# Layer-0 post-norm residual updates: the last two channel tiles shared out to ScalarE and GpSimd, with new semaphores and a scratch tile

A Trainium2 kernel in raw Bass, reviewed for correctness before it was run.

## The reference

~~~python
import jax, jax.numpy as jnp
from jax import lax
import numpy as np
D_MODEL = 1024
BATCH = 1
SEQ = 256
DEPTH = 2
GRID_W = 64
CTX_LEN = 256
HEAD_DIM = 64
BRANCH_W = 512
N_BRANCH = 3
A_HEADS = 8
A_KV_HEADS = 2
A_GROUP = A_HEADS // A_KV_HEADS
WINDOW = 128
A_KV_W = A_KV_HEADS * HEAD_DIM
CONV_K = 3
NA_HEADS = 8
NA_ROWS_MAX = 8
NA_COLS = 16
ROPE_BASE = 10000.0
IN_SIZES = (BRANCH_W, A_KV_W, A_KV_W, BRANCH_W, BRANCH_W, BRANCH_W, BRANCH_W, BRANCH_W, BRANCH_W, N_BRANCH * D_MODEL)
IN_COLS = sum(IN_SIZES)
FFN_DENSE = 2816
N_EXPERTS = 8
TOP_K = 2
FFN_EXPERT = 3584
MOE_BLOCK = 128
N_DENSE = (DEPTH + 1) // 2
N_MOE = DEPTH // 2
RMS_EPS = 1e-6
kernel_name = "hybrid_gated_window_conv_natten_moe_dit"
def rmsnorm(x, g):
    xf = x.astype(jnp.float32)
    y = xf * lax.rsqrt(jnp.mean(xf * xf, axis=-1, keepdims=True) + RMS_EPS)
    return (y * g.astype(jnp.float32)).astype(x.dtype)
def modulate(h, shift, scale):
    return h * (1 + scale) + shift
def split_cols(z):
    parts, off = [], 0
    for n in IN_SIZES:
        parts.append(z[..., off:off + n])
        off += n
    return parts
def to_heads(t, n_heads):
    return t.reshape(t.shape[0], t.shape[1], n_heads, HEAD_DIM)
def axial_rope_tables(n_tokens, dtype):
    pos = jnp.arange(n_tokens)
    row = (pos // GRID_W).astype(jnp.float32)
    col = (pos % GRID_W).astype(jnp.float32)
    half = HEAD_DIM // 2
    inv = 1.0 / (ROPE_BASE ** (jnp.arange(0, half, 2, dtype=jnp.float32) / half))
    ar = row[:, None] * inv[None]
    ac = col[:, None] * inv[None]
    ang = jnp.concatenate([ar, ar, ac, ac], axis=-1)[:, None, :]
    return jnp.cos(ang).astype(dtype), jnp.sin(ang).astype(dtype)
def axial_rope(t, cos, sin):
    half, quarter = HEAD_DIM // 2, HEAD_DIM // 4
    def rot(u):
        return jnp.concatenate([-u[..., quarter:], u[..., :quarter]], axis=-1)
    rotated = jnp.concatenate([rot(t[..., :half]), rot(t[..., half:])], axis=-1)
    return t * cos + rotated * sin
def joint_softmax(parts, sink=None):
    m = parts[0].max(axis=-1, keepdims=True)
    for s in parts[1:]:
        m = jnp.maximum(m, s.max(axis=-1, keepdims=True))
    if sink is not None:
        m = jnp.maximum(m, sink)
    es = [jnp.exp(s - m) for s in parts]
    den = es[0].sum(axis=-1, keepdims=True)
    for e in es[1:]:
        den = den + e.sum(axis=-1, keepdims=True)
    if sink is not None:
        den = den + jnp.exp(sink - m)
    return [e / den for e in es]
def window_gqa(q, k, v, kc, vc, sink):
    b, s = q.shape[:2]
    nb = s // WINDOW
    scale = HEAD_DIM ** -0.5
    qb = q.reshape(b, nb, WINDOW, A_KV_HEADS, A_GROUP, HEAD_DIM)
    def band(t):
        tp = jnp.pad(t.reshape(b, nb, WINDOW, A_KV_HEADS, HEAD_DIM), ((0, 0), (1, 1), (0, 0), (0, 0), (0, 0)))
        return jnp.concatenate([tp[:, :-2], tp[:, 1:-1], tp[:, 2:]], axis=2)
    kb, vb = band(k), band(v)
    qpos = jnp.arange(s).reshape(nb, WINDOW)
    kpos = (jnp.arange(nb)[:, None] - 1) * WINDOW + jnp.arange(3 * WINDOW)[None]
    valid = ((jnp.abs(qpos[:, :, None] - kpos[:, None, :]) <= WINDOW)
             & (kpos[:, None, :] >= 0) & (kpos[:, None, :] < s))
    s_win = jnp.einsum('bnqkgd,bnjkd->bnkgqj', qb, kb, preferred_element_type=jnp.float32) * scale
    s_win = jnp.where(valid[None, :, None, None], s_win, -jnp.inf)
    s_ctx = jnp.einsum('bnqkgd,bjkd->bnkgqj', qb, kc, preferred_element_type=jnp.float32) * scale
    sk = sink.astype(jnp.float32).reshape(A_KV_HEADS, A_GROUP)[:, :, None, None]
    p_win, p_ctx = joint_softmax([s_win, s_ctx], sk)
    o = (jnp.einsum('bnkgqj,bnjkd->bnqkgd', p_win.astype(vb.dtype), vb)
         + jnp.einsum('bnkgqj,bjkd->bnqkgd', p_ctx.astype(vc.dtype), vc))
    return o.reshape(b, s, A_HEADS * HEAD_DIM)
def context_gqa(q, k, v, sink):
    b, n = q.shape[:2]
    qg = q.reshape(b, n, A_KV_HEADS, A_GROUP, HEAD_DIM)
    s = jnp.einsum('blkgd,bjkd->bkglj', qg, k, preferred_element_type=jnp.float32) * HEAD_DIM ** -0.5
    sk = sink.astype(jnp.float32).reshape(A_KV_HEADS, A_GROUP)[:, :, None, None]
    (p,) = joint_softmax([s], sk)
    o = jnp.einsum('bkglj,bjkd->blkgd', p.astype(v.dtype), v)
    return o.reshape(b, n, A_HEADS * HEAD_DIM)
def short_conv(x_in, gate_b, gate_c, w):
    u = gate_c * x_in
    v = lax.conv_general_dilated(u, w[:, None, :].astype(u.dtype), window_strides=(1,),
                                 padding=((CONV_K // 2, CONV_K // 2),),
                                 dimension_numbers=('NWC', 'WIO', 'NWC'),
                                 feature_group_count=u.shape[-1])
    return gate_b * v
def neighbourhood_attn(q, k, v, kc, vc, rpb):
    b, s = q.shape[:2]
    rows = s // GRID_W
    kr = min(NA_ROWS_MAX, rows)
    kcn = NA_COLS
    scale = HEAD_DIM ** -0.5
    qg = q.reshape(b, rows, GRID_W, NA_HEADS, HEAD_DIM)
    kg = k.reshape(b, rows, GRID_W, NA_HEADS, HEAD_DIM)
    vg = v.reshape(b, rows, GRID_W, NA_HEADS, HEAD_DIM)
    r = jnp.arange(rows)
    row_idx = jnp.clip(r - kr // 2, 0, rows - kr)[:, None] + jnp.arange(kr)[None]
    k_rows = kg[:, row_idx]
    v_rows = vg[:, row_idx]
    col = jnp.arange(GRID_W)
    col_start = jnp.clip(col - kcn // 2, 0, GRID_W - kcn)
    col_ok = (col[None, :] >= col_start[:, None]) & (col[None, :] < col_start[:, None] + kcn)
    dr = row_idx - r[:, None] + NA_ROWS_MAX - 1
    dc = jnp.clip(col[None, :] - col[:, None], -(kcn - 1), kcn - 1) + kcn - 1
    bias = rpb.astype(jnp.float32)[:, dr[:, None, :, None], dc[None, :, None, :]]
    bias = jnp.where(col_ok[None, None, :, None, :], bias, -jnp.inf).transpose(1, 0, 2, 3, 4)
    s_nb = jnp.einsum('brqhd,brkjhd->brhqkj', qg, k_rows, preferred_element_type=jnp.float32) * scale + bias[None]
    s_nb = s_nb.reshape(b, rows, NA_HEADS, GRID_W, kr * GRID_W)
    s_ctx = jnp.einsum('brqhd,bjhd->brhqj', qg, kc, preferred_element_type=jnp.float32) * scale
    p_nb, p_ctx = joint_softmax([s_nb, s_ctx])
    p_nb = p_nb.reshape(b, rows, NA_HEADS, GRID_W, kr, GRID_W)
    o = (jnp.einsum('brhqkj,brkjhd->brqhd', p_nb.astype(v_rows.dtype), v_rows)
         + jnp.einsum('brhqj,bjhd->brqhd', p_ctx.astype(vc.dtype), vc))
    return o.reshape(b, s, NA_HEADS * HEAD_DIM)
def context_mha(q, k, v):
    s = jnp.einsum('blhd,bjhd->bhlj', q, k, preferred_element_type=jnp.float32) * HEAD_DIM ** -0.5
    (p,) = joint_softmax([s])
    o = jnp.einsum('bhlj,bjhd->blhd', p.astype(v.dtype), v)
    return o.reshape(q.shape[0], q.shape[1], NA_HEADS * HEAD_DIM)
def branch_merge(o_a, o_b, o_c, gate_pre, b_gate, w_branch, w_out):
    o = jnp.stack([o_a, o_b, o_c], axis=-2)
    proj = jnp.einsum('bnrc,rcd->bnrd', o, w_branch)
    g = jax.nn.sigmoid(gate_pre.reshape(*gate_pre.shape[:-1], N_BRANCH, D_MODEL) + b_gate.reshape(N_BRANCH, D_MODEL))
    return jnp.sum(g * proj, axis=-2) @ w_out
def mixer_sublayer(hx, hc, cos, sin, w_in, b_gate, sink, conv_w, rpb, w_branch, w_out, with_ctx_out):
    qa, ka, va, ux, gbx, gcx, qn, kn, vn, gx = split_cols(hx @ w_in)
    qa_c, ka_c, va_c, uc, gbc, gcc, qn_c, kn_c, vn_c, gc = split_cols(hc @ w_in)
    ka_c, va_c = to_heads(ka_c, A_KV_HEADS), to_heads(va_c, A_KV_HEADS)
    kn_c, vn_c = to_heads(kn_c, NA_HEADS), to_heads(vn_c, NA_HEADS)
    o_a = window_gqa(axial_rope(to_heads(qa, A_HEADS), cos, sin), axial_rope(to_heads(ka, A_KV_HEADS), cos, sin),
                     to_heads(va, A_KV_HEADS), ka_c, va_c, sink)
    o_b = short_conv(ux, gbx, gcx, conv_w)
    o_c = neighbourhood_attn(to_heads(qn, NA_HEADS), to_heads(kn, NA_HEADS), to_heads(vn, NA_HEADS), kn_c, vn_c, rpb)
    y_x = branch_merge(o_a, o_b, o_c, gx, b_gate, w_branch, w_out)
    if not with_ctx_out:
        return y_x, None
    o_a_c = context_gqa(to_heads(qa_c, A_HEADS), ka_c, va_c, sink)
    o_b_c = short_conv(uc, gbc, gcc, conv_w)
    o_c_c = context_mha(to_heads(qn_c, NA_HEADS), kn_c, vn_c)
    y_c = branch_merge(o_a_c, o_b_c, o_c_c, gc, b_gate, w_branch, w_out)
    return y_x, y_c
def swiglu(h, w_gu, w_dn):
    g, u = jnp.split(h @ w_gu, 2, axis=-1)
    return (jax.nn.silu(g) * u) @ w_dn
def moe_swiglu(xt, w_router, b_router, w_gu, w_dn):
    t = xt.shape[0]
    logits = (xt @ w_router).astype(jnp.float32) + b_router.astype(jnp.float32)
    top_v, top_e = lax.top_k(logits, TOP_K)
    gates = jax.nn.softmax(top_v, axis=-1)
    n_assign = t * TOP_K
    e_flat = top_e.reshape(-1)
    tok_flat = jnp.repeat(jnp.arange(t, dtype=jnp.int32), TOP_K)
    g_flat = gates.reshape(-1)
    order = jnp.argsort(e_flat)
    e_s, tok_s, g_s = e_flat[order], tok_flat[order], g_flat[order]
    counts = jnp.bincount(e_flat, length=N_EXPERTS)
    padded = (counts + MOE_BLOCK - 1) // MOE_BLOCK * MOE_BLOCK
    start = jnp.cumsum(counts) - counts
    ends = jnp.cumsum(padded)
    pstart = ends - padded
    dest = pstart[e_s] + jnp.arange(n_assign) - start[e_s]
    n_blocks = -(-n_assign // MOE_BLOCK) + N_EXPERTS
    n_rows = n_blocks * MOE_BLOCK
    row_tok = jnp.full((n_rows,), t, jnp.int32).at[dest].set(tok_s)
    row_gate = jnp.zeros((n_rows,), jnp.float32).at[dest].set(g_s)
    block_e = jnp.clip(jnp.searchsorted(ends, jnp.arange(n_blocks) * MOE_BLOCK, side='right'), 0, N_EXPERTS - 1)
    x_pad = jnp.concatenate([xt, jnp.zeros((1, xt.shape[1]), xt.dtype)], axis=0)
    xb = x_pad[row_tok].reshape(n_blocks, MOE_BLOCK, xt.shape[1])
    def expert_block(args):
        xblk, e = args
        g, u = jnp.split(xblk @ w_gu[e], 2, axis=-1)
        return (jax.nn.silu(g) * u) @ w_dn[e]
    yb = lax.map(expert_block, (xb, block_e)).reshape(n_rows, xt.shape[1])
    yb = yb * row_gate[:, None].astype(yb.dtype)
    return jnp.zeros((t + 1, xt.shape[1]), yb.dtype).at[row_tok].add(yb)[:t]
def channel_mixer(h, layer, w_gu_dense, w_dn_dense, w_router, b_router, w_gu_moe, w_dn_moe):
    if layer % 2 == 0:
        return swiglu(h, w_gu_dense[layer // 2], w_dn_dense[layer // 2])
    b, n, d = h.shape
    i = layer // 2
    return moe_swiglu(h.reshape(b * n, d), w_router[i], b_router[i], w_gu_moe[i], w_dn_moe[i]).reshape(b, n, d)
def setup_inputs(seed: int = 0) -> dict:
    key = jax.random.key(seed)
    ks = jax.random.split(key, 24)
    D = D_MODEL
    def nrm(k, shape, s):
        return jax.random.normal(k, shape, jnp.float32) * s
    return {
        "x": nrm(ks[0], (BATCH, SEQ, D), 1.0),
        "c": nrm(ks[1], (BATCH, D), 1.0),
        "ctx": nrm(ks[2], (BATCH, CTX_LEN, D), 1.0),
        "c_ctx": nrm(ks[3], (D,), 1.0),
        "w_ada": nrm(ks[4], (DEPTH, D, 6 * D), 0.5 * D ** -0.5),
        "b_ada": nrm(ks[5], (DEPTH, 6 * D), 0.02),
        "g_pre_mix": 1.0 + nrm(ks[6], (DEPTH, D), 0.02),
        "g_post_mix": 1.0 + nrm(ks[7], (DEPTH, D), 0.02),
        "g_pre_ffn": 1.0 + nrm(ks[8], (DEPTH, D), 0.02),
        "g_post_ffn": 1.0 + nrm(ks[9], (DEPTH, D), 0.02),
        "w_in": nrm(ks[10], (DEPTH, D, IN_COLS), D ** -0.5),
        "b_gate": nrm(ks[11], (DEPTH, N_BRANCH * D), 0.02),
        "sink": nrm(ks[12], (DEPTH, A_HEADS), 0.5),
        "conv_w": nrm(ks[13], (DEPTH, CONV_K, BRANCH_W), CONV_K ** -0.5),
        "rpb": nrm(ks[14], (DEPTH, NA_HEADS, 2 * NA_ROWS_MAX - 1, 2 * NA_COLS - 1), 0.1),
        "w_branch": nrm(ks[15], (DEPTH, N_BRANCH, BRANCH_W, D), BRANCH_W ** -0.5),
        "w_out": nrm(ks[16], (DEPTH, D, D), D ** -0.5),
        "w_gu_dense": nrm(ks[17], (N_DENSE, D, 2 * FFN_DENSE), D ** -0.5),
        "w_dn_dense": nrm(ks[18], (N_DENSE, FFN_DENSE, D), FFN_DENSE ** -0.5),
        "w_router": nrm(ks[19], (N_MOE, D, N_EXPERTS), D ** -0.5),
        "b_router": nrm(ks[20], (N_MOE, N_EXPERTS), 0.01),
        "w_gu_moe": nrm(ks[21], (N_MOE, N_EXPERTS, D, 2 * FFN_EXPERT), D ** -0.5),
        "w_dn_moe": nrm(ks[22], (N_MOE, N_EXPERTS, FFN_EXPERT, D), FFN_EXPERT ** -0.5),
    }
def reference(x, c, ctx, c_ctx, w_ada, b_ada, g_pre_mix, g_post_mix, g_pre_ffn, g_post_ffn, w_in, b_gate,
              sink, conv_w, rpb, w_branch, w_out, w_gu_dense, w_dn_dense, w_router, b_router, w_gu_moe, w_dn_moe):
    cos, sin = axial_rope_tables(x.shape[1], x.dtype)
    h_ctx = ctx
    for l in range(DEPTH):
        update_ctx = l < DEPTH - 1
        mod_x = (jax.nn.silu(c) @ w_ada[l] + b_ada[l])[:, None, :]
        mod_c = jax.nn.silu(c_ctx) @ w_ada[l] + b_ada[l]
        sh1, sc1, gt1, sh2, sc2, gt2 = jnp.split(mod_x, 6, axis=-1)
        csh1, csc1, cgt1, csh2, csc2, cgt2 = jnp.split(mod_c, 6, axis=-1)
        hx = modulate(rmsnorm(x, g_pre_mix[l]), sh1, sc1)
        hc = modulate(rmsnorm(h_ctx, g_pre_mix[l]), csh1, csc1)
        y_x, y_c = mixer_sublayer(hx, hc, cos, sin, w_in[l], b_gate[l], sink[l], conv_w[l], rpb[l],
                                  w_branch[l], w_out[l], update_ctx)
        x = x + gt1 * rmsnorm(y_x, g_post_mix[l])
        hx = modulate(rmsnorm(x, g_pre_ffn[l]), sh2, sc2)
        x = x + gt2 * rmsnorm(channel_mixer(hx, l, w_gu_dense, w_dn_dense, w_router, b_router, w_gu_moe, w_dn_moe), g_post_ffn[l])
        if update_ctx:
            h_ctx = h_ctx + cgt1 * rmsnorm(y_c, g_post_mix[l])
            hc = modulate(rmsnorm(h_ctx, g_pre_ffn[l]), csh2, csc2)
            h_ctx = h_ctx + cgt2 * rmsnorm(channel_mixer(hc, l, w_gu_dense, w_dn_dense, w_router, b_router, w_gu_moe, w_dn_moe), g_post_ffn[l])
    return x
_drawn_inputs = setup_inputs
def setup_inputs(seed=0):
    import zlib
    import numpy as np
    out = dict(_drawn_inputs(seed))
    spreads = {}
    factors = {'g_post_mix': 2.933,
     'g_post_ffn': 6.484,
     'b_gate': 3.424,
     'sink': 8.0,
     'rpb': 8.0,
     'b_router': 3.46}
    for name, (base, spread) in spreads.items():
        noise = np.random.default_rng([zlib.crc32(name.encode()), seed]).standard_normal(out[name].shape)
        drawn = base * np.exp(spread * noise) if base else spread * noise
        out[name] = __import__('jax').numpy.asarray(drawn.astype(out[name].dtype))
    for name, factor in factors.items():
        out[name] = (out[name] * factor).astype(out[name].dtype)
    return out
~~~

## The kernel before

This version passed the check below.

Parts that the change does not touch are left out, as marked.

~~~python
import numpy as np
import concourse.bass as bass
from concourse import mybir
from contextlib import ExitStack
F32 = mybir.dt.float32
F32R = mybir.dt.float32r
I32 = mybir.dt.int32
ALU = mybir.AluOpType
ACT = mybir.ActivationFunctionType
AX = mybir.AxisListType
P = 128
D = 1024
KT = D // P
SEQ = 256
TOK = 512
HD = 64
BW = 512
BT = BW // P
DEPTH = 2
WINDOW = 128
GRID_W = 64
NA_COLS = 16
RPB_R, RPB_C = 15, 31
FFN_D = 2816
FFN_E = 3584
NE = 8
EPS = 1e-6
BIG = 1e30
F_HALF = (12, 10)
CAP = 96
TG = CAP // 32
GU_GROUPS = FFN_E // 512
GU_SLABS = 4 * GU_GROUPS
FE_T = FFN_E // P
DN_SLABS = FE_T // 2
JOB_SLABS = GU_SLABS + DN_SLABS
RAW_E = 14
MAX_JOBS = max(sum(-(-n // CAP) for n in ([256] * a + [193] * b + [97] * c + [max(0, 512 - 256 * a - 193 * b - 97 * c)]))
               + NE - 1 - a - b - c for a in range(3) for b in range(3) for c in range(6) if 256 * a + 193 * b + 97 * c <= 512)
N_LIST = MAX_JOBS + 1
MIN_JOBS = NE
V_GPRE, V_GPOST, V_GPREF, V_GPOSTF, V_BGATE, V_BADA, V_CONV, V_SINK = 0, 8, 16, 24, 32, 56, 104, 116
V_ALL = 124
# ... lines 44 to 96 left out
ADA_SLABS = 24
ADA_FIRST = 8
ADA_FFN = sum(F_HALF)
ADA_MIXER = [(0, s) for s in range(ADA_FIRST, ADA_SLABS)] + [(1, s) for s in range(ADA_SLABS - ADA_FFN)]
ADA_ORDER = [s for i in range(ADA_FIRST // 2) for s in (i, ADA_FIRST // 2 + i)]
ADA_BESIDE_A = 8
PLANS = [mixer_plan(ADA_MIXER), mixer_plan([])]
DN_STAGE = KT
# ... lines 105 to 111 left out
def build_program(nc, a, out):
    ctx = ExitStack()
    with ctx:
        def sb(name, shape, dt=F32):
            return ctx.enter_context(nc.sbuf_tensor(name, shape, dt))
        def sem(name):
            return ctx.enter_context(nc.semaphore(name))
        raw = sb("raw", [P, 2, 2048])
        dense = ExitStack()
        opr = dense.enter_context(nc.sbuf_tensor("opr", [P, 12288], F32R))
        hx = dense.enter_context(nc.sbuf_tensor("hx", [P, 2, KT, TOK], F32R))
        wsp = dense.enter_context(nc.sbuf_tensor("wsp", [P, 4, 2, 1024], F32R))
        dense.close()
        slabs = sb("slabs", [P, RAW_E, 2048])
        slab_e = [slabs[:, n, :] for n in [4, 5, 6, 7, 8, 9, 10, 11, 12, 13, 0, 1, 2, 3]]
        xm = sb("xm", [P, 2, KT, SEQ])
        M = sb("M", [P, 14336])
        def view(t, at, *shape):
# ... lines 130 to 133 left out
            if len(shape) == 3:
                v = v.rearrange("p (a b c) -> p a b c", b=shape[1], c=shape[2])
            return v
        o_br = [view(opr, 4096 * r, 2, BT, TOK) for r in range(3)]
        m_sp = view(opr, 0, 2, KT, TOK)
        hF = view(opr, 0, 2, 12, TOK)
        qa = view(M, 0, BT, TOK)
        ka = view(M, 2048, TOK)
        V = view(M, 2560, 4, P + BW)
        qn = view(M, 5120, BT, TOK)
        kn = view(M, 7168, BT, TOK)
        cv = view(M, 5120, BT, TOK)
        cu = view(M, 7168, 2, TOK)
        ob = view(M, 8192, 2, TOK)
        vat = view(M, 8192, TOK)
        y = view(M, 5120, KT, TOK)
        bias = view(M, 9216, 2, 2, 256)
        hf2 = view(M, 9216, 2, TOK)
        pr = view(M, 10240, 2, TOK)
        sq = view(M, 10240, 2, TOK)
        c32 = view(M, 12288, KT, 32)
        sq4 = view(M, 9216, 4, TOK)
        adr_s, adr_a, adr_c, adr_f = (view(M, c, 2, 256) for c in (0, 9216, 2048, 4096))
        ada_s = [view(M, 512 + 2048 * j, 2048) for j in range(4)]
        ada_a = [xm[:, h, :, :].rearrange("p a b -> p (a b)") for h in range(2)]
        ada_c = view(M, 0, 2048)
        ada_f = [view(M, 2048 * j, 2048) for j in range(2)]
        def ada_rows(n):
            return (adr_a if n < ADA_BESIDE_A else adr_c)[:, n % 2, :]
        prT = view(M, 11264, 2, 4, P)
        rs = view(M, 11264, TOK)
        sd = view(M, 11776, TOK)
        gt = view(M, 12800, 2, TOK)
        gt3 = view(M, 12800, 3, TOK)
# ... lines 168 to 199 left out
        mod = sb("mod", [P, 2, 6, KT, 2])
        am = sb("am", [P, 4, KT, 2])
        bgh = sb("bgh", [P, 24])
        st = sb("st", [P, 4, 5])
        wr = sb("wr", [P, KT, NE])
        br = sb("br", [P, NE])
# ... lines 206 to 208 left out
        xs = nc.dram_tensor("moe_rows", (MAX_JOBS + 1, CAP, D), F32).ap()
        ys = nc.dram_tensor("moe_out", (MAX_JOBS, TG, 32, D), F32).ap()
        pp = [ctx.enter_context(nc.psum_tensor(f"pp{i}", [P, 512], F32)) for i in range(2)]
        S = [ctx.enter_context(nc.psum_tensor(f"S{i}", [P, 512], F32)) for i in range(2)]
        T = [ctx.enter_context(nc.psum_tensor(f"T{i}", [P, 512], F32)) for i in range(2)]
        O = [ctx.enter_context(nc.psum_tensor(f"O{i}", [P, 512], F32)) for i in range(2)]
        cols_bank = T + O
        raw_full = [sem(f"raw_full{i}") for i in range(2)]
        ada_full, first_mod = [sem(f"ada_full{j}") for j in range(4)], sem("first_mod")
        hi_done, lo_done = sem("hi_done"), sem("lo_done")
        tile_done = sem("tile_done")
        taken = [sem(f"taken{i}") for i in range(2)]
        consts_in, vec_in = sem("consts_in"), sem("vec_in")
        x_in, x_back, rc_in = [sem("x_in0"), sem("x_in1")], sem("x_back"), sem("rc_in")
        c_ready, eps_ready = sem("c_ready"), sem("eps_ready")
        row_copied, cols_done, mod_ready = sem("row_copied"), sem("cols_done"), sem("mod_ready")
        sq_done, sum_done, sd_done = sem("sq_done"), sem("sum_done"), sem("sd_done")
        sq_added = sem("sq_added")
        scaled, affine, h_split = sem("scaled"), sem("affine"), sem("h_split")
        x_upd = sem("x_upd")
        ob_split, m_split = sem("ob_split"), sem("m_split")
        scores_done, pre_done, exp_done = sem("scores_done"), sem("pre_done"), sem("exp_done")
        probs_done, pT_done, pT_copied, pv_done = sem("probs_done"), sem("pT_done"), sem("pT_copied"), sem("pv_done")
        o_hi, o_split = sem("o_hi"), sem("o_split")
        bias_in, bias_ready = [sem("bias_in0"), sem("bias_in1")], sem("bias_ready")
        silu_done, gu_taken, hF_done = sem("silu_done"), sem("gu_taken"), sem("hF_done")
        act_self, dve_self, pool_self = sem("act_self"), sem("dve_self"), sem("pool_self")
        rt_pe, rt_act, rt_dve, routed, ht_copied = sem("rt_pe"), sem("rt_act"), sem("rt_dve"), sem("routed"), sem("ht_copied")
        zeroed, zero_out, pos_ready, xs_in, x_full, y_out = (sem(n) for n in ("zeroed", "zero_out", "pos_ready", "xs_in", "x_full", "y_out"))
        rows_back = [[sem(f"rows_back{c}{n}") for n in range(2)] for c in range(2)]
        ys_ready = sem("ys_ready")
        f_y, f_tok, f_sq, f_sum, f_sd, f_diag, f_t = (sem(n) for n in ("f_y", "f_tok", "f_sq", "f_sum", "f_sd", "f_diag", "f_t"))
        y_bank = [S + T, pp + O]
        og_ready, og_T, og_copied = sem("og_ready"), sem("og_T"), sem("og_copied")
# ... lines 243 to 279 left out
        N_SLABS = len(order)
        N_UNITS = units()
# ... lines 282 to 334 left out
        T_DENSE, USE_DENSE = t, list(use)
# ... lines 336 to 396 left out
        def _(sp):
# ... lines 398 to 415 left out
            for k in (0, KT // 2):
                sp.dma_start(xm[:, :, k:k + KT // 2, :], a["x_both"][:, :, k:k + KT // 2, :]).then_inc(x_in[k // 4], 16)
            for j in range(4):
                load_ada(j)
# ... lines 420 to 432 left out
            def expert_slab(e, i, r):
                sp.dma_start(slab_e[i % RAW_E], a["w_moe"][bass.ds(e * JOB_SLABS + r, 1), :, :]
                             .rearrange("a p n -> (a p) n")).then_inc(e_raw[i % RAW_E], 16)
            sp.wait_ge(tile_done, step_of[1, "br", (2, KT - 1)]["t"])
            for i in range(6):
                expert_slab(0, i, i)
# ... lines 439 to 462 left out
            for k in (0, KT // 2):
                sp.wait_ge(x_upd, 8 * 3 + k + KT // 2)
                sp.dma_start(out[:, k:k + KT // 2, :], xm[:, 0, k:k + KT // 2, :]).then_inc(out_done, 16)
            sp.wait_ge(out_done, 32)
        @block.gpsimd
        def _(pool):
            own = Own(pool, pool_self)
            pool.memset(eps[:], EPS).then_inc(eps_ready, 1)
            pool.memset(mean[:], 1.0 / D).then_inc(eps_ready, 1)
            own.link(pool.memset(sel[:], 0.0))
            for n in range(3):
                own.link(pool.affine_select(out=sel[:], in_=sel[:], compare_op=ALU.not_equal, fill=1.0,
                                            base=-32 * n, pattern=[[-1, 2]], channel_multiplier=1))
            pool.affine_select(out=sel[:], in_=sel[:], compare_op=ALU.not_equal, fill=1.0,
                               base=-96, pattern=[[-1, 2]], channel_multiplier=1).then_inc(eps_ready, 1)
            def mask_bias(l, head):
                pool.wait_ge(bias_in[head % 2], 16 * (4 * l + head // 2 + 1))
                bv = bias[:, head % 2, :, :].rearrange("p a (b c) -> p (a b) c", c=GRID_W)
                cm = cmask[:].rearrange("p (a c) -> p a c", a=1).to_broadcast([P, 8, GRID_W])
                pool.tensor_tensor(bv, bv, cm, ALU.add).then_inc(bias_ready, 1)
                pool.wait_ge(bias_ready, head_base[l, 1] + head + 1)
            for head in range(8):
                mask_bias(0, head)
            pool.wait_ge(x_upd, 8)
            pool.memset(zero, 0.0).then_inc(zeroed, 1)
            pool.wait_ge(zeroed, 1)
            for j in range(MAX_JOBS + 1):
                pool.dma_start(xs[j], zero[0:CAP, :]).then_inc(zero_out, 16)
            for j in range(MAX_JOBS):
                pool.dma_start(ys[j].rearrange("g p n -> (g p) n"), zero[0:CAP, :]).then_inc(zero_out, 16)
            for head in range(8):
                mask_bias(1, head)
            xs_rows, ys_rows = xs.rearrange("a p n -> (a p) n"), ys.rearrange("a g p n -> (a g p) n")
            pool.wait_ge(zero_out, 16 * (2 * MAX_JOBS + 1))
            pool.wait_ge(pos_ready, 1)
            pool.wait_ge(ht_copied, 4)
            for c in range(2):
                for n in range(2):
                    pool.indirect_dma_start(out=xs_rows, out_offset=bass.IndirectOffsetOnAxis(ap=posi[:, 2 * c + n:2 * c + n + 1], axis=0),
                                            in_=ht[:, n, :], in_offset=None).then_inc(xs_in, 16)
            pool.wait_ge(ys_ready, 1)
            for n in range(2):
                for c in range(2):
                    pool.indirect_dma_start(out=back[c][n], out_offset=None, in_=ys_rows,
                                            in_offset=bass.IndirectOffsetOnAxis(ap=posi[:, 2 * c + n:2 * c + n + 1], axis=0)
                                            ).then_inc(rows_back[c][n], 16)
        @block.scalar
        def _(act):
            own = Own(act, act_self)
            nxt = [0]
            def split_hi(slot, rslot, half, w, gval, tdep):
                if half == 0:
                    act.wait_ge(raw_full[rslot], gval)
                if tdep is not None:
                    act.wait_ge(tile_done, tdep)
                act.activation(wsp[:, slot, 0, 0:w], raw[:, rslot, half * w:half * w + w], ACT.Copy
                               ).then_inc(hi_done, 1)
            def split_to(u, row=None):
                while nxt[0] <= u and nxt[0] < N_UNITS and (row is None or ready(nxt[0], row)):
                    n = nxt[0]
                    split_hi(n % 4, n // 2 % 2, n % 2, width[n], 16 * (n // 4 + 1), last_use[n - 4] if n >= 4 else None)
# ... lines 524 to 526 left out
                    split_to(nxt[0] + 1)
                    return
                for h in range(2):
                    u = u0 + 2 * (s + 1) + h
                    td = t0 + 6 * i + (-1, 1)[s] + h if gated else t0 + 4 * i + 2 * s - 1 + h
                    split_hi(u % 4, u // 2 % 2, h, w, 16 * (u // 4 + 1) + 16 * i, td)
                if last:
                    nxt[0] += 2
            def use_table(func):
                act.activation(tab[:], eps[0:1, :], func)
            act.wait_ge(vec_in, 32)
            act.activation(cf[:], cc[:], ACT.Tanh, scale=0.5).then_inc(c_ready, 1)
            def norm_root(n, N):
                act.wait_ge(sum_done, 8 * (n + 1))
                act.activation(sd[:, 0:N], O[1][:, 0:N], ACT.Sqrt, bias=eps[:]).then_inc(sd_done, 1)
            def square(src, n, k, N):
                if n in (1, 3, 5) and k >= 2:
                    act.wait_ge(sq_added, 7 * (n // 2) + k - 1)
                elif n:
                    act.wait_ge(sum_done, 8 * n + k - 1)
                elif k >= 4:
                    act.wait_ge(sum_done, k - 3)
                dst = sq[:, k % 2, 0:N] if n else sq4[:, k % 4, 0:N]
                if len(src.shape) == 3:
                    dst = dst.rearrange("p (a b) -> p a b", b=SEQ)
                act.activation(dst, src, ACT.Square).then_inc(sq_done, 1)
            def start():
                act.wait_ge(eps_ready, 3)
                use_table(ACT.Sqrt)
                for k in range(KT):
                    act.wait_ge(x_in[k // 4], 16)
                    square(xm[:, :, k, :], 0, k, TOK)
                norm_root(0, TOK)
                def rows(i):
                    for j in (2 * i, 2 * i + 1):
                        act.wait_ge(tile_done, j + 1)
                        act.activation(adr_s[:, j % 2, :], S[j % 2][:, 0:256], ACT.Copy).then_inc(row_copied, 1)
                rows(0)
                for i in range(ADA_FIRST // 2):
# ... lines 566 to 570 left out
                    if i == 1:
                        split_to(1)
                act.wait_ge(mod_ready, 1)
                use_table(ACT.Exp)
            def affine_step(n, l, which, N, k):
                act.wait_ge(scaled, 8 * (n // 2) + k + 1)
                for s in range(N // SEQ):
                    c = slice(SEQ * s, SEQ * s + SEQ)
                    dst = hfa[:, k, :] if n == 6 else hx[:, 0, k, c]
                    act.activation(dst, gt[:, k % 2, c], ACT.Identity, bias=mod[:, l, 3 * which, k, s:s + 1]
                                   ).then_inc(affine, 1)
            def prenorm(n, l, which, N, hcount):
                for k in range(KT):
                    act.wait_ge(x_upd, 8 * hcount[0] + k + 1)
                    square(xm[:, :, k, :] if N == TOK else xm[:, 0, k, :], n, k, N)
                norm_root(n, N)
                act.wait_ge(mod_ready, (1, 2, 3, 3)[n // 2])
                for k in range(KT):
                    affine_step(n, l, which, N, k)
# ... lines 590 to 592 left out
            def attn(l, b, s):
                units = attn_units(l)
                nqt = (TOK if l == 0 else SEQ) // P
                for half in range(2):
                    n = 2 * (s - 1) + half
                    if 0 <= n < len(units):
# ... lines 599 to 603 left out
                        act.activation(prT[:, half, 0:kts, :], T[half][:, 0:kts * P].rearrange("p (a b) -> p a b", b=P),
                                       ACT.Copy).then_inc(pT_copied, 1)
                for half in range(2):
                    n = 2 * s + half
                    if n < len(units):
                        tt, qt, _ = units[n]
                        w = unit_base[l, b] + n
                        N = TOK if qt < 2 else SEQ
# ... lines 612 to 622 left out
                if 0 <= 2 * (s - 3) < len(units) and units[2 * (s - 3)][1] == nqt - 1:
                    tt = units[2 * (s - 3)][0]
                    ot = otile_base[l, b] + tt
                    act.wait_ge(pv_done, unit_base[l, b] + 2 * (s - 3) + 2)
                    act.activation(o_br[2 * b][:, 0, tt, 0:nqt * P], O[ot % 2][:, 0:nqt * P], ACT.Copy).then_inc(o_hi, 1)
            def mixer(l, nn, hcount):
                nq = TOK if l == 0 else SEQ
                for row in mixer_steps[l]:
# ... lines 631 to 635 left out
                    src = pp[bank]
                    def take(dst, s=None, scale=1.0, func=ACT.Copy, **kw):
                        act.wait_ge(tile_done, row["t"])
                        act.activation(dst, s if s is not None else src[:, 0:nq], func, scale=scale, **kw
                                       ).then_inc(taken[bank], 1)
                    if what == "ada":
                        n = ADA_MIXER.index(i)
                        if n >= 2:
                            act.wait_ge(tile_done, step_of[l, "ada_t", ADA_MIXER[n - 2]]["t"])
                        take(ada_rows(n), src[:, 0:256])
                    elif what == "ka":
# ... lines 647 to 653 left out
                    elif what == "qn":
                        if i == 0:
                            act.wait_ge(ob_split, 4 * (l + 1))
                        take(qn[:, i, 0:nq], scale=HD ** -0.5)
                    elif what == "kn":
                        take(kn[:, i, :], src[:, :])
                    elif what == "vn":
                        s, tp = i
                        if i == (1, 0):
                            act.wait_ge(h_split, 8 * (2 * l + 1))
                            if l == 0:
                                wait_taken(act, step_of[0, "ada_t", ADA_MIXER[ADA_BESIDE_A - 1]])
                            load_bias(l, 0)
                            load_bias(l, 1)
                        take(V[:, 2 * tp:2 * tp + 2, P + 256 * s:P + 256 * s + 256],
                             src[:, :].rearrange("p (a b) -> p a b", b=256))
                    elif what == "ux":
                        if i >= 2:
                            wait_taken(act, step_of[l, "gc", i - 2])
                        take(gt[:, i % 2, 0:nq])
                    elif what == "gx":
                        r, n = i
                        if n >= 2 or r:
                            wait_taken(act, step_of[l, "br", (r, n - 2) if n >= 2 else (r - 1, n + 6)])
                        take(gt[:, n % 2, 0:nq], func=ACT.Tanh, scale=0.5, bias=bgh[:, 8 * r + n:8 * r + n + 1])
                    elif what == "wout":
                        act.wait_ge(tile_done, row["t"])
                        if i == 0:
                            use_table(ACT.Sqrt)
                        if i == 0 and l == 0:
                            act.wait_ge(m_split, 8)
                            act.dma_start(xm[:], a["x_both"]).then_inc(x_back, 16)
                        square(src[:, 0:nq], nn, i, nq)
                        act.activation(y[:, i, 0:nq], src[:, 0:nq], ACT.Copy).then_inc(taken[bank], 1)
                    if what in ("ada", "br") or (l == 1 and what == "gx"):
                        split_to(N_UNITS, row)
                norm_root(nn, nq)
            def ffn():
                for h in range(2):
                    u0, t0, nF = u_gu[h], t_gu[h], F_HALF[h]
                    split_to(u0 + 1)
                    n = nF // 2
                    nxt[0] = u0 + 4 * (n - 1) + 2
                    def body(i, last):
                        for s in range(2):
                            stage_ahead(u0, True, t0, 1024, i, s, last)
                            act.wait_ge(tile_done, t0 + 6 * i + 3 * s + 1)
                            act.activation(gt[:, s, :], S[s][:, :], ACT.Silu).then_inc(silu_done, 1)
                            act.wait_ge(tile_done, t0 + 6 * i + 3 * s + 3)
                            act.activation(adr_f[:, s, :], pp[s][:, 0:256], ACT.Copy).then_inc(taken[s], 1)
                    body.own_per = 0
                    loop(act, n, body)
                    u0, t0 = u_dn[h], t_dn[h]
                    w = nF * P // 2
                    if h == 0:
# ... lines 709 to 711 left out
                        def body(i, last):
                            for s in range(2):
                                stage_ahead(u0, False, t0, w, i, s, last)
                                act.wait_ge(tile_done, t0 + 4 * i + 2 * s + 2)
                                act.wait_ge(zero_out, 16 * (2 * MAX_JOBS + 1))
                                act.activation(y[:, bass.ds(2 * i + s, 1), :], pp[s][:, :].rearrange("p (a b) -> p a b", a=1),
                                               ACT.Copy).then_inc(taken[s], 1)
                        body.own_per = 0
                        loop(act, n, body)
                    else:
                        use_table(ACT.Sqrt)
                        for n in range(KT):
                            split_to(u0 + 2 * n + 3)
                            act.wait_ge(taken[n % 2], use_dn[1] + n // 2 + 1)
                            square(y[:, n, :], 3, n, TOK)
                norm_root(3, TOK)
            start()
            mixer(0, 1, None)
            prenorm(2, 0, 1, TOK, (0, 1))
            ffn()
            prenorm(4, 1, 0, TOK, (1, 2))
            mixer(1, 5, None)
            wait_taken(act, step_of[1, "rope_q", 3])
            act.dma_start(ctab[:], a["routing"]).then_inc(rc_in, 16)
            prenorm(6, 1, 1, SEQ, (2, 3))
            for n in range(4):
                act.wait_ge(rt_pe, n + 2)
                act.activation(ht[:, n // 2, 512 * (n % 2):512 * (n % 2) + 512], [pp[0], pp[1], S[0], S[1]][n][:, :],
                               ACT.Copy).then_inc(ht_copied, 1)
            act.wait_ge(rt_dve, 1)
            act.activation(rt[:, 8:10], rt[:, 10:12], ACT.Exp).then_inc(rt_act, 1)
            act.wait_ge(routed, 1)
            last = act.value_load(jobs[0:1, N_LIST + 1:N_LIST + 2], min_val=MIN_JOBS - 1, max_val=MAX_JOBS - 1)
            def take_rows(j):
                act.wait_ge(e_gath, j + 1)
                for n in range(2):
                    act.activation(xg[:, 4 * n:4 * n + 4, :], pp[n][:, 0:4 * CAP].rearrange("p (a b) -> p a b", b=CAP),
                                   ACT.Copy).then_inc(e_xg, 1)
            take_rows(0)
            def expert_slab(e, i):
                act.dma_start(slab_e[i % RAW_E], a["w_moe"][bass.ds(e * JOB_SLABS + i, 1), :, :]
                              .rearrange("a p n -> (a p) n")).then_inc(e_raw[i % RAW_E], 16)
            def channels(j, first=False, more=True):
# ... lines 755 to 757 left out
                for u in range(JOB_SLABS if more else JOB_SLABS - RAW_E):
# ... lines 759 to 772 left out
                    if first and q in (3, 5):
                        n = (q - 3) // 2
                        act.wait_ge(og_T, n + 1)
                        act.activation(og[:, :, P * n:P * n + P], pp[1][:, 0:TG * P].rearrange("p (a b) -> p a b", b=P),
                                       ACT.Copy).then_inc(og_copied, 1)
            def job(j, first=False):
                channels(j, first)
                act.wait_ge(e_used, j * JOB_SLABS + (RAW_E + JOB_SLABS))
                act.wait_ge(y_out, j * 64 + 64)
                act.activation(yb[:, 0:2, :], O[0][:, :].rearrange("p (a b) -> p a b", b=256), ACT.Copy).then_inc(e_yb, 1)
                act.activation(yb[:, 2, :], O[1][:, 0:256], ACT.Copy).then_inc(e_yb, 1)
                act.wait_ge(e_yb, j * 2 + 4)
                for c in range(4):
# ... lines 786 to 790 left out
            act.wait_ge(y_out, last * 64 + 64)
            act.activation(tab[:], eps[0:1, :], ACT.Copy).then_inc(ys_ready, 1)
            channels(last, more=False)
            act.activation(tab[:], eps[0:1, :], ACT.Sqrt)
            act.wait_ge(e_used, last * JOB_SLABS + (RAW_E + JOB_SLABS))
            act.activation(yb[:, 0:2, :], O[0][:, :].rearrange("p (a b) -> p a b", b=256), ACT.Copy).then_inc(e_yb, 1)
            for n in range(2):
                for h in range(2):
# ... lines 799 to 801 left out
            for n in range(2):
                act.wait_ge(f_sum, n + 1)
                act.activation(rt[:, 178 + n:179 + n], rt[:, 204 + n:205 + n], ACT.Sqrt, scale=1.0 / D, bias=eps[:]).then_inc(f_sd, 1)
        @block.vector
        def _(dve):
# ... lines 807 to 843 left out
            def gate_bias(l):
                dve.tensor_scalar(bgh[:], vec[:, l, V_BGATE:V_BGATE + 24], 0.5, None, ALU.mult).then_inc(mod_ready, 1)
            def add_square(n, k, N):
                if k < 1:
# ... lines 848 to 851 left out
                dve.tensor_tensor(rs[:, 0:N], sq[:, 0, 0:N] if k == 1 else rs[:, 0:N], sq[:, k % 2, 0:N], ALU.add
                                  ).then_inc(sq_added, 2 if k == 1 else 1)
            def scale_step(n, which, N, k):
                ns = N // SEQ
                if k >= 2:
# ... lines 857 to 859 left out
                for s in range(ns):
# ... lines 861 to 865 left out
                    else:
                        own.mark(ins)
            def lo_step(n, l, which, N, k):
                ns = N // SEQ
                dve.wait_ge(affine, aff[0] + (k + 1) * ns)
                for s in range(ns):
                    c = slice(SEQ * s, SEQ * s + SEQ)
                    ins = dve.scalar_tensor_tensor(hx[:, 1, k, c], gt[:, k % 2, c], mod[:, l, 3 * which, k, s:s + 1],
                                                   hx[:, 0, k, c], ALU.add, ALU.subtract)
                    if s == ns - 1:
# ... lines 876 to 878 left out
            def start():
                gate_bias(0)
                dve.wait_ge(sd_done, 1)
                own.link(dve.reciprocal(rs[:], sd[:]))
                for i in range(ADA_FIRST // 2):
                    dve.wait_ge(cols_done, 2 * i + 2)
# ... lines 885 to 892 left out
                    if i == 1:
                        split_to(1)
                aff[0] += KT * 2
            def prenorm(n, l, which, N):
                dve.wait_ge(sd_done, n + 1)
                own.link(dve.reciprocal(rs[:, 0:N], sd[:, 0:N]))
                for k in range(KT + 1):
                    if k < KT:
                        scale_step(n, which, N, k)
                    if k >= 1 and n < 6:
                        lo_step(n, l, which, N, k - 1)
                aff[0] += KT * (N // SEQ)
            aff = [0]
            def postnorm(n, l, which, N, src):
                dve.wait_ge(sd_done, n + 1)
                own.link(dve.reciprocal(rs[:, 0:N], sd[:, 0:N]))
                if n == 1:
                    dve.wait_ge(x_back, 16)
                at = {}
                for k in range(KT + 1):
                    if k < KT:
                        if k >= 3:
                            dve.wait_ge(x_upd, 8 * pm[0] + k - 2)
                        at[k] = own.mark(dve.tensor_tensor(gt3[:, k % 3, 0:N], src[:, k, 0:N], rs[:, 0:N], ALU.mult))
                    if k:
                        dve.wait_ge(dve_self, at[k - 1])
                        for s in range(N // SEQ):
                            c = slice(SEQ * s, SEQ * s + SEQ)
                            ins = dve.scalar_tensor_tensor(xm[:, s, k - 1, :], gt3[:, (k - 1) % 3, c], am[:, 2 * which + 1, k - 1, s:s + 1],
                                                           xm[:, s, k - 1, :], ALU.mult, ALU.add)
                            if s == N // SEQ - 1:
                                ins.then_inc(x_upd, 1)
                            else:
                                own.mark(ins)
                pm[0] += 1
            pm = [0]
            def scale_probs(l, b, s):
                units = attn_units(l)
                for half in range(2):
                    n = 2 * s + half
                    if n < len(units):
                        w = unit_base[l, b] + n
                        N = TOK if units[n][1] < 2 else SEQ
                        sc = st[:, w % 4, :]
                        dve.wait_ge(exp_done, w + 1)
                        if b == 0:
                            own.link(dve.tensor_tensor(sc[:, 2:3], sc[:, 2:3], sc[:, 3:4], ALU.add))
                        own.link(dve.reciprocal(sc[:, 4:5], sc[:, 2:3]))
                        dve.tensor_scalar(pr[:, half, 0:N], pr[:, half, 0:N], sc[:, 4:5], None, ALU.mult).then_inc(probs_done, 1)
            def attn(l, b, s):
                units = attn_units(l)
                nqt = (TOK if l == 0 else SEQ) // P
                for half in range(2):
                    n = 2 * s + half
                    if n < len(units):
                        tt, qt, _ = units[n]
                        w = unit_base[l, b] + n
                        N = TOK if qt < 2 else SEQ
                        sc = st[:, w % 4, :]
                        bank = S[half]
                        dve.wait_ge(scores_done, w + 1)
                        if qt < 2:
                            if b == 0:
                                c = slice(P, 2 * P) if qt == 0 else slice(0, P)
                                own.link(dve.tensor_tensor(bank[:, c], bank[:, c], wmask[:, qt, :], ALU.add))
                            else:
# ... lines 959 to 974 left out
            def mixer(l):
                nq = TOK if l == 0 else SEQ
                mg = xm[:].rearrange("p s (h k) c -> p (s h) (k c)", k=2) if l == 0 else xm[:, 1, :, :]
                for row in mixer_steps[l]:
# ... lines 979 to 998 left out
                    elif what == "gc":
                        dve.wait_ge(tile_done, row["t"])
                        wait_taken(dve, step_of[l, "ux", i])
                        u = cu[:, i % 2, :]
                        dve.tensor_tensor(u[:, 0:nq], src[:, 0:nq], gt[:, i % 2, 0:nq], ALU.mult).then_inc(taken[bank], 1)
# ... lines 1004 to 1019 left out
                    elif what == "br":
                        r, n = i
                        dve.wait_ge(tile_done, row["t"])
                        wait_taken(dve, step_of[l, "gx", i])
                        dst = mg[:, n, 0:nq] if r == 0 else tmp[:, 0:nq]
                        if tmp_read[0] is not None:
# ... lines 1026 to 1080 left out
            for part in (1, 2):
                own.link(am_part(0, part))
            am_part(0, 3).then_inc(mod_ready, 1)
            postnorm(1, 0, 0, TOK, y)
            prenorm(2, 0, 1, TOK)
# ... lines 1086 to 1096 left out
            L = rt[:, 16:32].rearrange("p (a b) -> p a b", b=NE)
# ... lines 1098 to 1100 left out
            AS = rt[:, 80:96].rearrange("p (a b) -> p a b", b=NE)
# ... lines 1102 to 1211 left out
            for k in range(KT):
                dve.wait_ge(f_t, k // 2 + 1)
                dve.scalar_tensor_tensor(xm[:, 0, k, :], y_bank[0][k // 2][:, SEQ * (k % 2):SEQ * (k % 2) + SEQ],
                                         am[:, 3, k, 0:1], xm[:, 0, k, :], ALU.mult, ALU.add).then_inc(x_upd, 1)
        @block.tensor
        def _(pe):
# ... lines 1218 to 1233 left out
            def norm_sum_added(n, N):
                pe.wait_ge(sq_added, 7 * (n // 2) + 7)
                mm(O[1][:, 0:N], mean[:], rs[:, 0:N], start=True, stop=False).then_inc(sum_done, 4)
                pe.wait_ge(sq_done, 8 * n + 8)
                mm(O[1][:, 0:N], mean[:], sq[:, 1, 0:N], start=False, stop=True).then_inc(sum_done, 4)
# ... lines 1239 to 1278 left out
            def attn(l, b, s):
                units = attn_units(l)
                base = unit_base[l, b]
                if 2 * s < len(units):
                    tt, qt, _ = units[2 * s]
                    w = base + 2 * s
                    wait_taken(pe, step_of[l, "rope_q" if b == 0 else "qn", tt])
                    if w >= 2:
                        pe.wait_ge(exp_done, w)
                    if b == 0:
                        wait_taken(pe, step_of[l, "rope_k", 0])
                        q, keys = qa[:, tt, P * qt:P * qt + P], ka
                    else:
                        wait_taken(pe, step_of[l, "kn", tt])
                        q, keys = qn[:, tt, P * qt:P * qt + P], kn[:, tt, :]
                    k0 = 0 if qt < 2 else SEQ
                    N = (TOK - k0) // 2
# ... lines 1296 to 1301 left out
                if 0 <= 2 * (s - 2) < len(units):
# ... lines 1303 to 1309 left out
                    if s - 2 == 0:
                        if b == 0:
                            wait_taken(pe, step_of[l, "va_t", 0])
                        else:
                            for key in ((0, 0), (0, 1), (1, 0), (1, 1)):
                                wait_taken(pe, step_of[l, "vn", key])
                    for n, k in enumerate(kts):
                        for half in range(2):
# ... lines 1318 to 1333 left out
            def mixer(l, nn, hs):
                nq = TOK if l == 0 else SEQ
                for row in mixer_steps[l]:
# ... lines 1337 to 1360 left out
                    elif what == "ada_t":
                        wait_taken(pe, step_of[l, "ada", i])
                        ins = ada_turn(dst, 0, ada_rows(ADA_MIXER.index(i)))
                    elif what in ("rope_q", "rope_k"):
                        wait_taken(pe, step_of[l, "qa" if what == "rope_q" else "ka", i])
                        v = qa[:, i, 0:SEQ] if what == "rope_q" else ka[:, 0:SEQ]
                        if i == 0:
                            pe.wait_ge(consts_in, 16 * 7)
                        ins = mm(dst[:, 0:SEQ], rot[:], v, start=True, stop=True)
                    elif what == "va_t":
                        wait_taken(pe, step_of[l, "va", 0])
                        for k in range(4):
                            ins = pe.transpose(dst[:, P * k:P * k + P], vat[:, P * k:P * k + P], ident[:])
# ... lines 1374 to 1384 left out
                    else:
# ... lines 1386 to 1396 left out
                        N = TOK if what in ("ka", "va", "kn") else nq
# ... lines 1398 to 1649 left out
def _shape_constants():
# ... lines 1651 to 1664 left out
    cs = np.stack([np.tile(np.cos(ang).T, (2, 1)), np.tile(np.sin(ang).T, (2, 1))], axis=1).astype(np.float32)
# ... lines 1666 to 1670 left out
    cmask = np.tile(np.where(ok, 0.0, -BIG), (2, 1))
# ... lines 1672 to 1705 left out
def kernel(**inputs):
# ... lines 1707 to 1711 left out
    aps = {k: nc.dram_tensor(f"in_{k}", v.shape, _mybir.dt.from_np(v.dtype), kind="ExternalInput").ap()
           for k, v in arrays.items()}
    out = nc.dram_tensor("out_x", (P, KT, SEQ), _mybir.dt.float32, kind="ExternalOutput").ap()
# ... lines 1715 to 1719 left out
~~~

## The change

In the two full-width post-norms of layer 0, the vector engine alone applied `x += gate * y / rms` to all eight channel tiles. The change gives tiles 6 and 7 to idle engines: ScalarE multiplies those rows of `y` by the gate column in place, and GpSimd multiplies by `rs` into `gtp` and adds into `xm`. The vector engine keeps tiles 0 to 5. It then passes GpSimd's completions on through `x_upd`, so that all later consumers keep their waits.

~~~diff
--- before.py
+++ after.py
@@ -145,8 +145,9 @@
         cv = view(M, 5120, BT, TOK)
         cu = view(M, 7168, 2, TOK)
         ob = view(M, 8192, 2, TOK)
         vat = view(M, 8192, TOK)
+        gtp = view(M, 4608, TOK)
         y = view(M, 5120, KT, TOK)
         bias = view(M, 9216, 2, 2, 256)
         hf2 = view(M, 9216, 2, TOK)
         pr = view(M, 10240, 2, TOK)
@@ -223,8 +224,10 @@
         c_ready, eps_ready = sem("c_ready"), sem("eps_ready")
         row_copied, cols_done, mod_ready = sem("row_copied"), sem("cols_done"), sem("mod_ready")
         sq_done, sum_done, sd_done = sem("sq_done"), sem("sum_done"), sem("sd_done")
         sq_added = sem("sq_added")
+        rs_ready, x_pool, pool_t = sem("rs_ready"), sem("x_pool"), sem("pool_t")
+        y_scaled = sem("y_scaled")
         scaled, affine, h_split = sem("scaled"), sem("affine"), sem("h_split")
         x_upd = sem("x_upd")
         ob_split, m_split = sem("ob_split"), sem("m_split")
         scores_done, pre_done, exp_done = sem("scores_done"), sem("pre_done"), sem("exp_done")
@@ -480,17 +483,28 @@
                 bv = bias[:, head % 2, :, :].rearrange("p a (b c) -> p (a b) c", c=GRID_W)
                 cm = cmask[:].rearrange("p (a c) -> p a c", a=1).to_broadcast([P, 8, GRID_W])
                 pool.tensor_tensor(bv, bv, cm, ALU.add).then_inc(bias_ready, 1)
                 pool.wait_ge(bias_ready, head_base[l, 1] + head + 1)
+            def postnorm_last(n):
+                pool.wait_ge(rs_ready, n // 2 + 1)
+                pool.wait_ge(y_scaled, 4 * (n // 2) + 4)
+                for k in range(KT - 2, KT):
+                    if n > 1 or k > KT - 2:
+                        pool.wait_ge(x_pool, 2 * (n // 2) + k - (KT - 2))
+                    pool.tensor_tensor(gtp, y[:, k, :], rs, ALU.mult).then_inc(pool_t, 1)
+                    pool.wait_ge(pool_t, 2 * (n // 2) + k - (KT - 2) + 1)
+                    pool.tensor_tensor(xm[:, :, k, :], xm[:, :, k, :], gtp.rearrange("p (a b) -> p a b", b=SEQ), ALU.add).then_inc(x_pool, 1)
             for head in range(8):
                 mask_bias(0, head)
+            postnorm_last(1)
             pool.wait_ge(x_upd, 8)
             pool.memset(zero, 0.0).then_inc(zeroed, 1)
             pool.wait_ge(zeroed, 1)
             for j in range(MAX_JOBS + 1):
                 pool.dma_start(xs[j], zero[0:CAP, :]).then_inc(zero_out, 16)
             for j in range(MAX_JOBS):
                 pool.dma_start(ys[j].rearrange("g p n -> (g p) n"), zero[0:CAP, :]).then_inc(zero_out, 16)
+            postnorm_last(3)
             for head in range(8):
                 mask_bias(1, head)
             xs_rows, ys_rows = xs.rearrange("a p n -> (a p) n"), ys.rearrange("a g p n -> (a g p) n")
             pool.wait_ge(zero_out, 16 * (2 * MAX_JOBS + 1))
@@ -538,8 +552,14 @@
             act.activation(cf[:], cc[:], ACT.Tanh, scale=0.5).then_inc(c_ready, 1)
             def norm_root(n, N):
                 act.wait_ge(sum_done, 8 * (n + 1))
                 act.activation(sd[:, 0:N], O[1][:, 0:N], ACT.Sqrt, bias=eps[:]).then_inc(sd_done, 1)
+            def scale_last(which):
+                act.wait_ge(mod_ready, 2)
+                for k in range(KT - 2, KT):
+                    for s in range(2):
+                        c = slice(SEQ * s, SEQ * s + SEQ)
+                        act.activation(y[:, k, c], y[:, k, c], ACT.Copy, scale=am[:, 2 * which + 1, k, s:s + 1]).then_inc(y_scaled, 1)
             def square(src, n, k, N):
                 if n in (1, 3, 5) and k >= 2:
                     act.wait_ge(sq_added, 7 * (n // 2) + k - 1)
                 elif n:
@@ -687,8 +707,12 @@
                         act.activation(y[:, i, 0:nq], src[:, 0:nq], ACT.Copy).then_inc(taken[bank], 1)
                     if what in ("ada", "br") or (l == 1 and what == "gx"):
                         split_to(N_UNITS, row)
                 norm_root(nn, nq)
+                if l == 0:
+                    for k in (KT - 2, KT - 1):
+                        wait_taken(act, step_of[0, "wout", k])
+                    scale_last(0)
             def ffn():
                 for h in range(2):
                     u0, t0, nF = u_gu[h], t_gu[h], F_HALF[h]
                     split_to(u0 + 1)
@@ -724,8 +748,9 @@
                             split_to(u0 + 2 * n + 3)
                             act.wait_ge(taken[n % 2], use_dn[1] + n // 2 + 1)
                             square(y[:, n, :], 3, n, TOK)
                 norm_root(3, TOK)
+                scale_last(1)
             start()
             mixer(0, 1, None)
             prenorm(2, 0, 1, TOK, (0, 1))
             ffn()
@@ -904,14 +929,20 @@
                 aff[0] += KT * (N // SEQ)
             aff = [0]
             def postnorm(n, l, which, N, src):
                 dve.wait_ge(sd_done, n + 1)
-                own.link(dve.reciprocal(rs[:, 0:N], sd[:, 0:N]))
                 if n == 1:
                     dve.wait_ge(x_back, 16)
+                mine = KT if N == SEQ else KT - 2
+                ins = dve.reciprocal(rs[:, 0:N], sd[:, 0:N])
+                if N == SEQ:
+                    own.link(ins)
+                else:
+                    ins.then_inc(rs_ready, 1)
+                    dve.wait_ge(rs_ready, n // 2 + 1)
                 at = {}
-                for k in range(KT + 1):
-                    if k < KT:
+                for k in range(mine + 1):
+                    if k < mine:
                         if k >= 3:
                             dve.wait_ge(x_upd, 8 * pm[0] + k - 2)
                         at[k] = own.mark(dve.tensor_tensor(gt3[:, k % 3, 0:N], src[:, k, 0:N], rs[:, 0:N], ALU.mult))
                     if k:
@@ -923,8 +954,11 @@
                             if s == N // SEQ - 1:
                                 ins.then_inc(x_upd, 1)
                             else:
                                 own.mark(ins)
+                for k in range(mine, KT):
+                    dve.wait_ge(x_pool, 2 * (n // 2) + k - mine + 1)
+                    dve.memset(st[0:1, k - mine, 0:1], 0.0).then_inc(x_upd, 1)
                 pm[0] += 1
             pm = [0]
             def scale_probs(l, b, s):
                 units = attn_units(l)
~~~

## The check

The check is the build for the chip, then a run in the instruction-level simulator with its race detector on. The run must end, and the outputs must be finite and agree with the reference within bounds. The ways it can end:

A. it passes
B. a data race: two accesses to the same memory (SBUF, PSUM or DRAM) that nothing orders, a PSUM bank conflict among them
C. a semaphore race: a wait that different increments can meet, or an increment or clear that is not ordered with a wait and can change what the wait sees
D. deadlock or hang: instructions wait on each other for ever, whether the build finds the cycle, the simulator stops, or the run times out
E. NaN or inf turns up in an output or on the way
F. wrong values: finite, but they differ from the reference by more than the check allows
G. a read of memory that was never written or still holds another tile's data, or an access out of bounds
H. the build refuses the kernel: no space, an operand or instruction that the hardware rules do not allow, or a check of the builder such as low-precision accumulation
I. the chip stops the program with an error

## The review, before the run

**Scratch `gtp`.** It covers columns 4608 to 5119 of `M`. `V` starts at 2560 with rows of 640, so tile 3 begins at 4480 and `gtp` lies exactly on its natten value part.
- Before n=1, the readers are PE's PV matmuls. ScalarE waits for the last `pv_done` before `o_hi`, then signals `y_scaled`, which GpSimd waits for.
- In the FFN, `ada_f` ends at 4096 and `adr_f` ends at 4608. `y` starts at 5120. No visible view collides.
- In layer 1, ScalarE writes `V` again only after `prenorm(4)`, which waits for `x_upd` 16, hence `x_pool` 4.
- Reuse between trips: n=1 k=7 waits `x_pool` 1, n=3 k=6 waits 2, and n=3 k=7 waits 3. `pool_t` waits run 1, 2, 3, 4. All match one increment per tile.

**`y` scaled in place.**
- At n=1, ScalarE wrote these rows itself and now waits on both `wout` steps through `wait_taken`. The squares came from PSUM, so the norm does not see scaled values.
- At n=3, the vector engine wrote `y` and ScalarE waited on `taken` before each `square(y[:, n, :], 3, n, TOK)`. `norm_root(3, TOK)` waits for `sum_done` 32 before `scale_last(1)`, so those squares have finished.
- `y_scaled` gains 4 per call, against waits of 4 and 8.
- The vector engine no longer reads tiles 6 and 7 there (`mine = KT - 2`).

**`am` read by ScalarE.** `am_part(0, 3).then_inc(mod_ready, 1)` follows linked parts 1 and 2. With `gate_bias(0)` that makes `mod_ready` 2, the value waited for. Part 3 is still layer 0's at n=3. A later overwrite comes after the vector engine's `x_pool` 4 wait, which covers ScalarE's reads.

**`rs`.** The reciprocal signals `rs_ready` 1 and 2, and both the vector engine and GpSimd wait for it. The next reciprocal comes after the `x_pool` waits. n=5 keeps `own.link`, so the count stays at two.

**`xm` and the reload.** The wait for `x_back` now stands before the reciprocal, so `rs_ready` also orders GpSimd's access after the DMA. GpSimd touches tiles 6 and 7, and the vector engine touches 0 to 5. The old kernel already let ScalarE read one strided tile while another was being written, so that pattern is accepted.

**`x_upd`.** There are six increments from the updates and two from the memsets, eight as before. Each memset follows `dve.wait_ge(x_pool, 2 * (n // 2) + k - mine + 1)`. ScalarE's wait for 7 therefore means tile 6 is done, and its wait for 8 means tile 7 is done. All increments stay on one in-order engine, as before. The dummy target `st[0:1, 0..1, 0:1]` is an attention statistic. The vector engine has waited for every `exp_done` of layer 0, and layer 1 should fill it again. The part that fills column 0 is not shown.

**Deadlock.** ScalarE waits for `mod_ready` 2 earlier than before. Its next step was already a wait for `x_upd` 1, which also needs the vector engine past `mixer(0)`, so there is no new cycle. GpSimd's n=3 part stands after the zeroing DMAs are issued and before layer 1's masks. Those masks need biases that ScalarE loads only after `prenorm(4)`. `zero` is still written after `x_upd` 8.

**Numerics and operands.** `(y*am)*rs + x` replaces `(y*rs)*am + x`, the same up to fp32 rounding. Column `s` goes with tokens `SEQ*s` in both. GpSimd's operands are all SBUF fp32, and the shapes `[P, 2, 256]` agree.

**Least trust:** `ACT.Copy` with a `[P, 1]` `scale`. The visible code uses `Copy` only with immediate scales, although the Trainium skill's "ScalarE: Activation LUTs" allows scale as a per-partition pointer. Next come the views left out of the listing that might lie over `gtp`.

Chances: A 88%, B 4%, C 1%, D 2%, E 0.5%, F 2%, G 0.5%, H 1.5%, I 0.5%.

Forecast: A

## The result

The version passed the check. It also gave the right result on a Trainium2 chip.

## An earlier try

An earlier version of this change failed with a data race:

~~~text
RaceCondition: Single-core race (core 0)
READ(M) without proper synchronization with prior op WRITE(M) which is Activation instruction #383, but this READ is only synchronized with Activation instructions through #382.
Prior Instruction I-2038 : ACT Activation out=[dt.float32@M_set+8704:[[14336, 128], [1, 512]]] in=[dt.float32@pp1_set:[[512, 128], [1, 512]], 0, 1, 0] func=ActivationFunctionType.Copy  update:S[taken1]++1
Current Instruction I-2044 : ACT Activation out=[dt.float32@M_set+8704:[[14336, 128], [1, 256]]] in=[dt.float32@M_set+8704:[[14336, 128], [1, 256]], 0, dt.float32@am_set+30:[[64, 128], [1, 1]], 0] func=ActivationFunctionType.Copy  update:S[y_scaled]++1
~~~

From that version to this one:

~~~diff
--- before.py
+++ after.py
@@ -703,18 +703,20 @@
                         if i == 0 and l == 0:
                             act.wait_ge(m_split, 8)
                             act.dma_start(xm[:], a["x_both"]).then_inc(x_back, 16)
                         square(src[:, 0:nq], nn, i, nq)
                         act.activation(y[:, i, 0:nq], src[:, 0:nq], ACT.Copy).then_inc(taken[bank], 1)
                     if what in ("ada", "br") or (l == 1 and what == "gx"):
                         split_to(N_UNITS, row)
                 norm_root(nn, nq)
                 if l == 0:
+                    for k in (KT - 2, KT - 1):
+                        wait_taken(act, step_of[0, "wout", k])
                     scale_last(0)
             def ffn():
                 for h in range(2):
                     u0, t0, nF = u_gu[h], t_gu[h], F_HALF[h]
                     split_to(u0 + 1)
                     n = nF // 2
                     nxt[0] = u0 + 4 * (n - 1) + 2
                     def body(i, last):
                         for s in range(2):
~~~

## Which parts matter

Each of these was run through the same check:

- the change without its part at lines 908 to 927 (from `own.link(dve.reciprocal(rs[:, 0:N], sd[:, 0:N]))`) of the kernel before: failed with a data race ("RaceCondition: Single-core race (core 0) / READ(M) without proper synchronization with prior op WRITE(M) which is Activation instruction #385, but this READ is only synchronized with Activation instructions through #384. / Prior Instruction I-2044 : ACT Activation wait:S[mod_ready]>=2 out=[dt.float32@M_set+8192:[[14336, 128], [1, 256]]] in=[dt.float32@M_set+8192:[[14336, 128], [1, 256]], 0, dt.float32@am_set+28:[[64, 128], [1, 1]], 0] func=ActivationFunctionType.Copy  update:S[y_scaled]++1")

## Why

**The scaled rows of `y` at n=1.** This is the riskiest place, because ScalarE reads and overwrites rows that ScalarE itself wrote. In the `wout` branch each trip issues `square(src[:, 0:nq], nn, i, nq)` and then the copy into `y[:, i, 0:nq]`, which increments `taken[bank]`. `norm_root` waits for `sum_done` 16, and PE's last sum waits for `sq_done` 16. That chain ends at the square of tile 7, one instruction before the copy of tile 7.

The earlier try shows exactly this gap. The write at `M_set+8704` is 5120 + 7·512, so it is tile 7. The `am_set+30` operand is 1·16 + 7·2 + 0, so the reader is k=7, s=0. The tool says the read is "only synchronized with Activation instructions through #382", while the write is #383. By the same count #382 is the square of tile 7.

The repair is `wait_taken(act, step_of[0, "wout", k])` for both tiles. By the count, the copy of tile 6 came before #382 and was already covered, so the wait for tile 7 is the one that closes the report. A run with only that wait was not run.

**The same rows at n=3.** No such wait is needed there. `scale_last(1)` follows `norm_root(3, TOK)`, which waits for `sum_done` 32. PE's last sum behind it waits for `sq_done` 32, so the square of `y[:, 7, :]` has finished. The vector engine's writes were already waited for through `taken` before each square.

**Who owns tiles 6 and 7.** The vector engine stops at `mine = KT - 2`. With the whole `postnorm` part left out, the check reports a race on `M`. The write is at `M_set+8192`, tile 6, s=0, numbered #385, and the reader is ordered only through #384. The reader is not printed. It is most likely the vector engine's old multiply of `src[:, 6, 0:N]`, whose latest tie to ScalarE is the wait for `sd_done`. Without that part nothing would raise `rs_ready` either, so GpSimd could not proceed, but the race came first.

**`rs`.** The reciprocal raises `rs_ready`, and GpSimd waits for 1 and then 2. `rs` is also the accumulator in `add_square`. Every later vector write to it follows the `x_pool` waits at the end of `postnorm`, which come after GpSimd's reads. Raising `x_upd` without those waits would have exposed both `rs` and `xm`; not run.

**`xm` and `x_upd`.** Six updates and two memsets give eight increments per layer-0 call, as before. The memset for tile 6 waits for `x_pool` 1 and the one for tile 7 for 2; at n=3 the values are 3 and 4. `prenorm` therefore still reads tile k after it is final. The `x_back` wait stands before the reciprocal, so `rs_ready` carries the reload to GpSimd too.

**`gtp`.** Columns 4608 to 5119 are exactly the natten values of tile 3 of `V`. ScalarE waits for `pv_done` before its `o_hi` copies and raises `y_scaled` afterwards. GpSimd waits for that. In layer 1, ScalarE rewrites these columns of `V` in its `vn` steps, after `prenorm(4, ...)` has waited up to `x_upd` 16.

**Numbers.** The squares at n=1 read PSUM and at n=3 precede the scaling, so the norm never sees scaled values.

The evidence does not settle whether each other new wait is needed, nor whether the change saves time. The views left out of the listing are covered only by the pass.

## On a chip

The finished version also gave the right result on a Trainium2 chip, so its pass held there, as the printed result states. Whether the earlier try's unordered read would have returned stale data on the chip was not run; the Trainium skill's "VectorE: DVE Perf Modes" reports stale same-engine reads without a semaphore, including a ScalarE accumulator output used as the next op's scale, but not this case.

## The review in hindsight

The forecast was right. The deciding step was the one on `y` at n=1: "ScalarE wrote these rows itself and now waits on both `wout` steps through `wait_taken`." The earlier try failed exactly where those waits were missing, at tile 7.

The review also named the guard that the left-out run most likely points to, though that run dropped the whole `postnorm` part and does not print the reader: "The vector engine no longer reads tiles 6 and 7 there (`mine = KT - 2`)."

One thing was thinner than it could have been. For n=3 the review traced `norm_root(3, TOK)` back to the finished squares. For n=1 it did not say why the same route falls short. The order of `square(...)` and then the copy in the `wout` branch shows that `sum_done` vouches for the square only, one instruction before the copy of tile 7. The least trust went to `ACT.Copy` with a `[P, 1]` scale. The tool's own print of the earlier try shows that operand built, with `am_set+30` in the scale place.

## What to carry to other kernels

When an engine updates in place what it wrote shortly before, look for a semaphore raised by that very write or by a later compute instruction of that engine, or for an explicit drain. A wait reached through a sibling instruction may end one instruction too early, as the square did here for the copy of tile 7. When work moves to another engine, take the old owner's accesses out in the same change, since the run that kept the old vector loop raced. Count the forwarded increments so that each old wait value still means the same tile.
